# Splitting the per-head GELU and gating into two halves of eight slots, with the first diagonals of a head built a turn earlier

A Trainium2 kernel in raw Bass, reviewed for correctness before it was run.

## The reference

~~~python
import jax, jax.numpy as jnp
from jax import lax
import numpy as np
D_MODEL = 1024
BATCH = 1
SEQ = 1024
DEPTH = 1
DEC_BATCH = 8
DEC_SEQ = 1
PAST_LEN = 8192
PAGE_SIZE = 128
N_META = 16
MIX_WIDTH = D_MODEL
CONV_WIDTH = MIX_WIDTH // 2
CONV_K = 3
RWKV_WIDTH = MIX_WIDTH - CONV_WIDTH
RWKV_HEAD = 64
RWKV_HEADS = RWKV_WIDTH // RWKV_HEAD
W_LORA = 32
A_LORA = 32
G_LORA = 96
RW_COLS = 3 * RWKV_WIDTH + W_LORA + A_LORA + G_LORA
IN_COLS = 3 * CONV_WIDTH + RW_COLS
PEER_HEADS = 8
N_KEYS = 128
N_EXPERTS = N_KEYS * N_KEYS
PEER_TOPK = 16
QUERY_DIM = 256
HALF = QUERY_DIM // 2
PEER_BLOCK = 128
LN_EPS = 1e-5
GN_EPS = RWKV_HEAD * 1e-5
ALPHA = (2 * DEPTH) ** 0.25
BETA = (8 * DEPTH) ** -0.25
kernel_name = 'hymba_conv_rwkv7_peer_step'
def layer_norm(x, g, b, eps=LN_EPS):
    xf = x.astype(jnp.float32)
    m = jnp.mean(xf, axis=-1, keepdims=True)
    var = jnp.mean(jnp.square(xf - m), axis=-1, keepdims=True)
    return ((xf - m) * lax.rsqrt(var + eps) * g + b).astype(x.dtype)
def wkv_scan(state, r, w, k, v, kk, a):
    def step(s, inp):
        r_t, w_t, k_t, v_t, kk_t, a_t = inp
        sa = jnp.einsum('bhvk,bhk->bhv', s, -kk_t)
        s = (s * w_t[:, :, None, :] + sa[..., None] * (kk_t * a_t)[:, :, None, :]
             + v_t[..., None] * k_t[:, :, None, :])
        return s, jnp.einsum('bhvk,bhk->bhv', s, r_t)
    xs = tuple(jnp.moveaxis(t, 1, 0) for t in (r, w, k, v, kk, a))
    s_fin, o = lax.scan(step, state, xs)
    return jnp.moveaxis(o, 0, 1), s_fin
def short_conv_group(p_cv, conv_buf, conv_w):
    S = p_cv.shape[1]
    bg, cg, hv = jnp.split(p_cv, 3, axis=-1)
    z = cg * hv
    zp = jnp.concatenate([conv_buf.astype(z.dtype), z], axis=1)
    conv = sum(conv_w[j] * zp[:, j:j + S] for j in range(CONV_K))
    return bg * conv, zp[:, -(CONV_K - 1):]
def rwkv7_group(p_rw, prev_rw, state, mu, w0, w_up, a0, a_up, g_up, k_k, k_a, r_k, gn_g, gn_b):
    B, S, _ = p_rw.shape
    f32 = jnp.float32
    shifted = jnp.concatenate([prev_rw[:, None, :], p_rw[:, :-1]], axis=1)
    m = p_rw + (shifted - p_rw) * mu
    cuts = [RWKV_WIDTH, 2 * RWKV_WIDTH, 3 * RWKV_WIDTH, 3 * RWKV_WIDTH + W_LORA,
            3 * RWKV_WIDTH + W_LORA + A_LORA]
    r, k, v, wd, ad, gd = jnp.split(m, cuts, axis=-1)
    w_log = -jax.nn.softplus(-(w0 + jnp.tanh(wd) @ w_up).astype(f32)) - 0.5
    decay = jnp.exp(-jnp.exp(w_log))
    a = jax.nn.sigmoid((a0 + ad @ a_up).astype(f32))
    g = jax.nn.sigmoid(gd) @ g_up
    heads = lambda t: t.astype(f32).reshape(B, S, RWKV_HEADS, RWKV_HEAD)
    r, k, v, decay, a = heads(r), heads(k), heads(v), heads(decay), heads(a)
    kk = k * k_k.astype(f32).reshape(RWKV_HEADS, RWKV_HEAD)
    kk = kk / jnp.maximum(jnp.sqrt(jnp.sum(kk * kk, axis=-1, keepdims=True)), 1e-12)
    k = k * (1.0 + (a - 1.0) * k_a.astype(f32).reshape(RWKV_HEADS, RWKV_HEAD))
    o, s_new = wkv_scan(state.astype(f32), r, decay, k, v, kk, a)
    om = jnp.mean(o, axis=-1, keepdims=True)
    ov = jnp.mean(jnp.square(o - om), axis=-1, keepdims=True)
    o = ((o - om) * lax.rsqrt(ov + GN_EPS) * gn_g.reshape(RWKV_HEADS, RWKV_HEAD)
         + gn_b.reshape(RWKV_HEADS, RWKV_HEAD))
    o = o + jnp.sum(r * k * r_k.astype(f32), axis=-1, keepdims=True) * v
    y = o.reshape(B, S, RWKV_WIDTH).astype(p_rw.dtype) * g
    return y, s_new
def peer_ffn(x, w_q, sub_keys, peer_u, peer_v):
    B, S, D = x.shape
    T = B * S
    xt = x.reshape(T, D)
    q = (xt @ w_q).astype(jnp.float32).reshape(T, PEER_HEADS, 2, HALF)
    sc = jnp.einsum('thpd,hpnd->thpn', q, sub_keys.astype(jnp.float32))
    s_top, i_top = lax.top_k(sc, PEER_TOPK)
    cand = (s_top[:, :, 0, :, None] + s_top[:, :, 1, None, :]).reshape(T, PEER_HEADS, PEER_TOPK * PEER_TOPK)
    cidx = (i_top[:, :, 0, :, None] * N_KEYS + i_top[:, :, 1, None, :]).reshape(T, PEER_HEADS, PEER_TOPK * PEER_TOPK)
    best, pos = lax.top_k(cand, PEER_TOPK)
    idx = jnp.take_along_axis(cidx, pos, axis=-1).reshape(T, PEER_HEADS * PEER_TOPK)
    gate = jax.nn.softmax(best, axis=-1).reshape(T, PEER_HEADS * PEER_TOPK).astype(x.dtype)
    n_blk = -(-T // PEER_BLOCK)
    pad = n_blk * PEER_BLOCK - T
    xb = jnp.pad(xt, ((0, pad), (0, 0))).reshape(n_blk, PEER_BLOCK, D)
    ib = jnp.pad(idx, ((0, pad), (0, 0))).reshape(n_blk, PEER_BLOCK, -1)
    gb = jnp.pad(gate, ((0, pad), (0, 0))).reshape(n_blk, PEER_BLOCK, -1)
    def block(args):
        xc, ic, gc = args
        hu = jnp.einsum('tkd,td->tk', peer_u[ic], xc)
        act = jax.nn.gelu(hu, approximate=False) * gc
        return jnp.einsum('tk,tkd->td', act, peer_v[ic])
    out = lax.map(block, (xb, ib, gb)).reshape(n_blk * PEER_BLOCK, D)[:T]
    return out.reshape(B, S, D)
def decoder_layer(h, shift_prev, conv_buf, wkv, lp):
    (w_in, conv_w, mu, w0, w_up, a0, a_up, g_up, k_k, k_a, r_k, gn_g, gn_b, w_o,
     ln1_g, ln1_b, w_q, sub_keys, peer_u, peer_v, ln2_g, ln2_b) = lp
    proj = h @ w_in
    prev_rw = shift_prev.astype(h.dtype) @ w_in[:, 3 * CONV_WIDTH:]
    y_cv, conv_new = short_conv_group(proj[..., :3 * CONV_WIDTH], conv_buf, conv_w)
    y_rw, wkv_new = rwkv7_group(proj[..., 3 * CONV_WIDTH:], prev_rw, wkv, mu, w0, w_up, a0, a_up,
                                g_up, k_k, k_a, r_k, gn_g, gn_b)
    mix = jnp.concatenate([y_cv, y_rw], axis=-1) @ w_o
    h1 = layer_norm(ALPHA * h + mix, ln1_g, ln1_b)
    h2 = layer_norm(ALPHA * h1 + peer_ffn(h1, w_q, sub_keys, peer_u, peer_v), ln2_g, ln2_b)
    return h2, h[:, -1], conv_new, wkv_new
def trunk(h, shift0, conv0, wkv0, params):
    shifts, convs, wkvs = [], [], []
    for l in range(DEPTH):
        lp = tuple(p[l] for p in params)
        h, s_new, c_new, w_new = decoder_layer(h, shift0[l], conv0[l], wkv0[l], lp)
        shifts.append(s_new.astype(h.dtype))
        convs.append(c_new.astype(h.dtype))
        wkvs.append(w_new.astype(h.dtype))
    return h, jnp.stack(convs), jnp.stack(shifts), jnp.stack(wkvs)
def setup_inputs(seed: int = 0) -> dict:
    key = jax.random.key(seed)
    ks = jax.random.split(key, 32)
    f32 = jnp.float32
    nrm = lambda k, shape, s: jax.random.normal(k, shape, f32) * s
    L = DEPTH
    return {
        'x_prompt': nrm(ks[0], (BATCH, SEQ, D_MODEL), 1.0),
        'x_sample': nrm(ks[1], (DEC_BATCH, DEC_SEQ, D_MODEL), 1.0),
        'state_conv': nrm(ks[2], (L, DEC_BATCH, CONV_K - 1, CONV_WIDTH), 0.5),
        'state_shift': nrm(ks[3], (L, DEC_BATCH, D_MODEL), 1.0),
        'state_wkv': nrm(ks[4], (L, DEC_BATCH, RWKV_HEADS, RWKV_HEAD, RWKV_HEAD), 0.3),
        'meta_tokens': nrm(ks[5], (N_META, D_MODEL), 1.0),
        'ln_in_g': 1.0 + nrm(ks[6], (D_MODEL,), 0.02),
        'ln_in_b': nrm(ks[7], (D_MODEL,), 0.02),
        'w_in': nrm(ks[8], (L, D_MODEL, IN_COLS), D_MODEL ** -0.5),
        'conv_w': nrm(ks[9], (L, CONV_K, CONV_WIDTH), CONV_K ** -0.5),
        'mu': jax.random.uniform(ks[10], (L, RW_COLS), f32),
        'w0': jax.random.uniform(ks[11], (L, RWKV_WIDTH), f32, -3.0, 2.0),
        'w_up': nrm(ks[12], (L, W_LORA, RWKV_WIDTH), 0.5 * W_LORA ** -0.5),
        'a0': nrm(ks[13], (L, RWKV_WIDTH), 0.5),
        'a_up': nrm(ks[14], (L, A_LORA, RWKV_WIDTH), A_LORA ** -0.5),
        'g_up': nrm(ks[15], (L, G_LORA, RWKV_WIDTH), G_LORA ** -0.5),
        'k_k': 0.85 + nrm(ks[16], (L, RWKV_WIDTH), 0.05),
        'k_a': 1.0 + nrm(ks[17], (L, RWKV_WIDTH), 0.05),
        'r_k': nrm(ks[18], (L, RWKV_HEADS, RWKV_HEAD), 0.1),
        'gn_g': 1.0 + nrm(ks[19], (L, RWKV_WIDTH), 0.02),
        'gn_b': nrm(ks[20], (L, RWKV_WIDTH), 0.02),
        'w_o': nrm(ks[21], (L, MIX_WIDTH, D_MODEL), BETA * MIX_WIDTH ** -0.5),
        'ln1_g': 1.0 + nrm(ks[22], (L, D_MODEL), 0.02),
        'ln1_b': nrm(ks[23], (L, D_MODEL), 0.02),
        'w_q': nrm(ks[24], (L, D_MODEL, PEER_HEADS * QUERY_DIM), D_MODEL ** -0.5),
        'sub_keys': nrm(ks[25], (L, PEER_HEADS, 2, N_KEYS, HALF), HALF ** -0.5),
        'peer_u': nrm(ks[26], (L, N_EXPERTS, D_MODEL), D_MODEL ** -0.5),
        'peer_v': nrm(ks[27], (L, N_EXPERTS, D_MODEL), BETA),
        'ln2_g': 1.0 + nrm(ks[28], (L, D_MODEL), 0.02),
        'ln2_b': nrm(ks[29], (L, D_MODEL), 0.02),
    }
def reference(x_prompt, x_sample, state_conv, state_shift, state_wkv, meta_tokens, ln_in_g, ln_in_b,
              w_in, conv_w, mu, w0, w_up, a0, a_up, g_up, k_k, k_a, r_k, gn_g, gn_b, w_o,
              ln1_g, ln1_b, w_q, sub_keys, peer_u, peer_v, ln2_g, ln2_b):
    params = (w_in, conv_w, mu, w0, w_up, a0, a_up, g_up, k_k, k_a, r_k, gn_g, gn_b, w_o,
              ln1_g, ln1_b, w_q, sub_keys, peer_u, peer_v, ln2_g, ln2_b)
    dt = x_prompt.dtype
    meta = jnp.broadcast_to(meta_tokens.astype(dt)[None], (BATCH, N_META, D_MODEL))
    hp = layer_norm(jnp.concatenate([meta, x_prompt], axis=1), ln_in_g, ln_in_b)
    z_shift = jnp.zeros((DEPTH, BATCH, D_MODEL), dt)
    z_conv = jnp.zeros((DEPTH, BATCH, CONV_K - 1, CONV_WIDTH), dt)
    z_wkv = jnp.zeros((DEPTH, BATCH, RWKV_HEADS, RWKV_HEAD, RWKV_HEAD), jnp.float32)
    hp, p_conv, p_shift, p_wkv = trunk(hp, z_shift, z_conv, z_wkv, params)
    y_prompt = hp[:, N_META:]
    hs = layer_norm(x_sample, ln_in_g, ln_in_b)
    y_sample, s_conv, s_shift, s_wkv = trunk(hs, state_shift, state_conv, state_wkv, params)
    return (y_prompt, y_sample, p_conv, p_shift, p_wkv, s_conv, s_shift, s_wkv)
_drawn_inputs = setup_inputs
def setup_inputs(seed=0):
    import zlib
    import numpy as np
    out = dict(_drawn_inputs(seed))
    spreads = {}
    factors = {'k_k': 3.203, 'gn_g': 3.309, 'gn_b': 3.445, 'ln2_g': 2.708, 'ln2_b': 2.929}
    for name, (base, spread) in spreads.items():
        noise = np.random.default_rng([zlib.crc32(name.encode()), seed]).standard_normal(out[name].shape)
        drawn = base * np.exp(spread * noise) if base else spread * noise
        out[name] = __import__('jax').numpy.asarray(drawn.astype(out[name].dtype))
    for name, factor in factors.items():
        out[name] = (out[name] * factor).astype(out[name].dtype)
    return out
~~~

## The kernel before

This version passed the check below.

Parts that the change does not touch are left out, as marked.

~~~python
from contextlib import ExitStack
import math
import concourse.bass as bass
from concourse import mybir
F32 = mybir.dt.float32
U32 = mybir.dt.uint32
ALU = mybir.AluOpType
ACT = mybir.ActivationFunctionType
AX_X = mybir.AxisListType.X
P = 128
D = 1024
KT = D // P
SEQ = 1024
NS = 8
N_META = 16
CONVW = 512
RW = 512
PAIRS = RW // P
HD = 64
HEADS = 8
W_LORA = A_LORA = 32
G_LORA = 96
RW0 = 3 * CONVW
LORA0 = RW0 + 3 * RW
C_META = 2 * NS
C_PROMPT = C_META + N_META
PROJ_COLS = C_PROMPT + SEQ
COLS3 = PROJ_COLS // 3
CHUNK = 64
WKV_OFF = 32
WKV_COLS = PROJ_COLS + WKV_OFF
CHUNKS = WKV_COLS // CHUNK
LN_EPS = 1e-5
GN_EPS = HD * 1e-5
ALPHA = 2.0 ** 0.25
LOG_DECAY = math.exp(-0.5)
PEER_HEADS = 8
N_KEYS = 128
TOPK = 16
SLOTS = PEER_HEADS * TOPK
TBLOCKS = SEQ // P
HP = 2 * PEER_HEADS
RING = 8
NEG = -3.0e38
# ... lines 45 to 58 left out
def input_phase(nc, t, d):
    ctx = ExitStack()
    with ctx:
        NX = 3
        xrow = ctx.enter_context(nc.sbuf_tensor("xrow", [P, NX, D], F32))
        ln_gb = ctx.enter_context(nc.sbuf_tensor("ln_gb", [P, 2, D], F32))
        stats = ctx.enter_context(nc.sbuf_tensor("stats", [P, NX, 12], F32))
        moments = ctx.enter_context(nc.sbuf_tensor("moments", [P, NX, 2], F32))
        rstd = ctx.enter_context(nc.sbuf_tensor("rstd", [P, NX, 1], F32))
        conv_rows = ctx.enter_context(nc.sbuf_tensor("conv_rows", [2 * NS, CONVW], F32))
        key_rows = ctx.enter_context(nc.sbuf_tensor("key_rows", [N_KEYS, HP, P], F32))
        par_rows = ctx.enter_context(nc.sbuf_tensor("par_rows", [PAR_COLS, P], F32))
        turned = ctx.enter_context(nc.psum_tensor("turned", [P, 2, 512], F32))
        keys_ps = ctx.enter_context(nc.psum_tensor("keys_ps", [P, 2, 4, N_KEYS], F32))
        turned2 = ctx.enter_context(nc.psum_tensor("turned2", [P, 2, 512], F32))
        sem = lambda n: ctx.enter_context(nc.semaphore(n))
# ... lines 75 to 81 left out
        TILES = 1 + TBLOCKS
# ... lines 83 to 137 left out
        def _(dve):
# ... lines 139 to 150 left out
            for i in range(TILES):
# ... lines 152 to 154 left out
                x = xrow[0:n, s, :]
                dve.wait_ge(std_ready, i + 1)
                step(dve.reciprocal(rstd[0:n, s, :], rstd[0:n, s, :]))
                step(dve.tensor_scalar(x, x, moments[0:n, s, 0:1], rstd[0:n, s, :], ALU.subtract, ALU.mult))
# ... lines 159 to 161 left out
        def _(pe):
# ... lines 163 to 177 left out
            for c in range(4):
                last = pe.transpose(turned[:, 1, c * 16:c * 16 + 16], conv_rows[:, c * P:(c + 1) * P], t.ident[0:16, 0:16])
            pe.transpose(turned[:, 1, 64:64 + PAR_COLS], par_rows[:, :], t.ident[0:PAR_COLS, 0:PAR_COLS]).then_inc(turned_ready, 1)
            pe.wait_ge(keys_loaded, 16)
            for g in range(HP // 4):
# ... lines 183 to 188 left out
        def _(act):
            act_chain = ctx.enter_context(nc.semaphore("in_act_chain"))
            def root(i):
                s, n = i % NX, rows[i]
                act.wait_ge(var_ready, i + 1)
                act.activation(rstd[0:n, s, :], rstd[0:n, s, :], ACT.Sqrt).then_inc(std_ready, 1)
            root(0)
            for i in range(TILES):
# ... lines 197 to 200 left out
                for half in range(2):
                    buf = (turned, turned2)[half]
                    act.wait_ge(turned_ready, 2 * i + 1 + half)
                    act.activation(t.hT[:, half * 4:half * 4 + 4, c0:c0 + n],
                                   buf[:, 0, :].rearrange("p (k n) -> p k n", k=4)[:, :, 0:n], ACT.Copy).then_inc(turned_read, 1)
            act.wait_ge(turned_ready, 2 * TILES + 1)
            act.activation(t.par[:, :], turned[:, 1, 64:64 + PAR_COLS], ACT.Copy).then_inc(act_chain, 1)
            act.activation(t.conv_state[:, :, :], turned[:, 1, 0:64].rearrange("p (c n) -> p c n", c=4), ACT.Copy).then_inc(act_chain, 1)
            act.wait_ge(act_chain, 2)
            for g in range(HP // 4):
                act.wait_ge(keys_turned, g + 1)
                act.activation(t.keysT[:, 4 * g:4 * g + 4, :], keys_ps[:, g % 2, :, :], ACT.Copy).then_inc(keys_read, 1)
def project_phase(nc, t, d):
    ctx = ExitStack()
    with ctx:
        sb = lambda n, s: ctx.enter_context(nc.sbuf_tensor(n, s, F32))
        sem = lambda n: ctx.enter_context(nc.semaphore(n))
        NW = 3
        OPERANDS = ("alpha", "beta", "kappa", "rho", "vT")
# ... lines 220 to 232 left out
        jobs_ps = [ctx.enter_context(nc.psum_tensor(f"job_ps{i}", [P, 3, 512], F32)) for i in range(2)]
# ... lines 234 to 311 left out
        def _(act):
            done = signals(act)
            done(act.activation(t.samp[:, 5, 0:1, 0], t.ident[:, 0:1], ACT.Copy), act_chain)
            for i, (kind, c, _, m) in enumerate(jobs):
# ... lines 316 to 328 left out
                elif kind == "w":
# ... lines 330 to 334 left out
                    act.wait_ge(sig_ready, c + 1)
                    act.activation(t.samp[:, 5, :, c], sig[:, 0:NS], ACT.Exp, scale=-LOG_DECAY).then_inc(act_chain, 1)
                elif kind == "a":
                    if c:
# ... lines 339 to 346 left out
                elif kind == "norm":
                    act.wait_ge(csig_ready, c + 1)
                    act.activation(p_inv[:, :], csig[:, :], ACT.Exp, scale=LOG_DECAY).then_inc(p_inv_ready, 1)
                    act.activation(sig[:, :], sig[:, :], ACT.Exp, scale=-LOG_DECAY).then_inc(p_prev_ready, 1)
                    act.wait_ge(p_inv_ready, c + 1)
                    act.activation(csig[:, :], csig[:, :], ACT.Exp, scale=-LOG_DECAY).then_inc(p_cum_ready, 1)
        @block.vector
        def _(dve):
# ... lines 355 to 420 left out
class Stages:
# ... lines 422 to 426 left out
    def done_by(self, ins, name):
        assert self.names[self.emitted % len(self.names)] == name, name
        self.emitted += 1
        ins.then_inc(self.sem, 1)
    def wait(self, eng, turn, *steps):
        steps = [(x, 0) if isinstance(x, str) else x for x in steps]
        eng.wait_ge(self.sem, turn * len(self.names) + max((1 - back) * len(self.names) + self.names.index(name) + 1
                                                         for name, back in steps))
PICK_STEPS = 16
# ... lines 436 to 482 left out
def pick_tiles(nc, ctx, name):
    k = Tiles()
    k.sums = ctx.enter_context(nc.sbuf_tensor(name + "_sums", [P, TOPK, TOPK], F32))
    k.sums2 = ctx.enter_context(nc.sbuf_tensor(name + "_sums2", [P, TOPK, TOPK], F32))
    k.place = ctx.enter_context(nc.sbuf_tensor(name + "_place", [P, TOPK], U32))
    k.half = ctx.enter_context(nc.sbuf_tensor(name + "_half", [P, 2, TOPK], U32))
    k.number = ctx.enter_context(nc.sbuf_tensor(name + "_number", [P, 2, TOPK], F32))
    k.iota = ctx.enter_context(nc.sbuf_tensor(name + "_iota", [P, TOPK], F32))
# ... lines 491 to 493 left out
class Stages:
# ... lines 495 to 499 left out
    def at(self, name):
        assert self.names[self.emitted % len(self.names)] == name, name
        self.emitted += 1
        return self.sem
    def value(self, turn, *steps):
        steps = [(x, 0) if isinstance(x, str) else x for x in steps]
        return turn * len(self.names) + max((1 - back) * len(self.names) + self.names.index(name) + 1 for name, back in steps)
def steady_phase(nc, t, d):
    ctx = ExitStack()
    with ctx:
        sb = lambda n, s, dt=F32: ctx.enter_context(nc.sbuf_tensor(n, s, dt))
        sem = lambda n: ctx.enter_context(nc.semaphore(n))
        H = PEER_HEADS
        flat = lambda x: x.rearrange("p a b -> p (a b)")
        N_CONSTS = 28
        DIAG_LEAD = 2
        NW = 4
        k = pick_tiles(nc, ctx, "ep")
        u, v = t.rings[:, 0:RING, :], t.rings[:, RING:2 * RING, :]
        diag = sb("diag", [P, RING, P])
        idx = sb("idx", [P, 4, TOPK], U32)
        best, neg_max = sb("head_best", [P, 2, TOPK]), sb("neg_max", [P, 2, 1])
        ex, total = sb("head_ex", [P, 2, TOPK]), sb("head_total", [P, 2, 1])
        hu, act_v = sb("hu", [P, 2, TOPK]), sb("act_v", [P, 2, TOPK])
        res, y = sb("res", [P, D]), sb("y_rows", [P, D])
        ln2_gb, ln1_gb = sb("ln2_gb", [P, 2, D]), sb("ln1_gb", [P, 2, D])
        stats, moments, rstd = sb("ep_stats", [P, 12]), sb("ep_moments", [P, 2]), sb("ep_rstd", [P, 1])
        ops = sb("ops", [P, 5, PAIRS, P])
        al2, be2, ka2, rh2, vt2 = (ops[:, j] for j in range(5))
# ... lines 529 to 546 left out
        UNITS, N_CONV_W = 9 * PAIRS, 5
        CONV_STEPS = (3 * 4 + 5) * PAIRS
        KINDS = ("cg", "hv", "bg")
        CONV_SLOTS = 86
# ... lines 551 to 555 left out
        BH, R = NS * HEADS, 3 * NS * PAIRS
# ... lines 557 to 560 left out
        PER = P // NS
        EACH = SLOTS // PER
# ... lines 563 to 571 left out
        SAMPLE_HEADS = {(5, 2): 0, (5, 7): 1, (5, 12): 2, (6, 2): 3, (6, 7): 4, (6, 12): 5, (7, 1): 6, (7, 3): 7}
        out_ps = ctx.enter_context(nc.psum_tensor("ep_ps", [P, 2, 512], F32))
        front_ps = ctx.enter_context(nc.psum_tensor("front_ps", [P, 4, 512], F32))
        bank = [front_ps[:, i, :] for i in range(4)]
        wide_ps = front_ps[:, 0:2, :]
        x_ps = ctx.enter_context(nc.psum_tensor("x_ps", [P, 2, 512], F32))
        x = flat(x_ps[:, :, :])
        u_landed = [sem(f"u_landed{s}") for s in range(RING)]
        v_landed = [sem(f"v_landed{s}") for s in range(RING)]
        wq_loaded = [sem(f"wq_loaded{s}") for s in range(NW)]
        consts, const_loaded, ops_loaded, h_loaded = sem("st_consts"), sem("st_const_loaded"), sem("ops_loaded"), sem("h_loaded")
        x_taken, turn_chain, block_chain, start_chain = sem("x_taken"), sem("turn_chain"), sem("block_chain"), sem("start_chain")
        picked, dots, gelu_ready, act_ready, diag_ready, v_used = (
            sem("picked"), sem("dots"), sem("gelu_ready"), sem("act_ready"), sem("diag_ready"), sem("v_used"))
        exp_ready, sum_read, var_ready, std_ready, y_ready, y_stored, y_free = (
            sem("exp_ready"), sem("sum_read"), sem("ep_var"), sem("ep_std"), sem("ep_y"), sem("ep_y_stored"), sem("y_free"))
        waited_pool, waited_dve, waited_pe, waited_sp = (sem(f"waited_{e}") for e in ("pool", "dve", "pe", "sp"))
        state_turned, state_out, state_stored, h1_stored = sem("state_turned"), sem("state_out"), sem("state_stored"), sem("h1_stored")
        sample_ready = sem("sample_ready")
        state_loaded, vecs_loaded, rows_stored, samp_stored = (
            sem("samp_state_loaded"), sem("samp_vecs_loaded"), sem("samp_rows_stored"), sem("samp_stored"))
        samp_turned, samp_copied, samp_chain = sem("samp_turned"), sem("samp_copied"), sem("samp_chain")
        SAMP_STEPS = 20
        conv_w_loaded = [sem(f"conv_w_loaded{i}") for i in range(N_CONV_W)]
        conv_done, conv_read, cg_ready, conv_chain, conv_y_ready = (
            sem("conv_done"), sem("conv_read"), sem("cg_ready"), sem("conv_chain"), sem("conv_y_ready"))
        conv_stored = [sem("conv_stored0"), sem("conv_stored1")]
        samp_diff, samp_exp, samp_picked, samp_idx_stored, samp_idx_loaded, x_samp_loaded = (
# ... lines 600 to 602 left out
        HALVES = [["U", "N", "BT", "U2", "N2", "KA", "R1", "U4", "Q1", "N4", "KT", "R2", "U8", "Q2", "N8"],
                  ["VT", "R3", "Q3", "BR", "MT", "M", "KR", "M2", "Z1", "X", "Z", "SA", "S", "O"]]
        PRODUCTS = HALVES[0] + HALVES[1]
# ... lines 606 to 626 left out
        NORM = 2 * len(PRODUCTS)
        MIX_AT = (4, 5, 7, 8, 10, 11, 13, 14)
        TURN_AT, H1T_AT, QUERY_AT = NORM + 20, NORM + 21, NORM + 22
        QUERIES_OVER, TOP_LAG = 38, 3
        SCORE_SLOTS = [QUERY_AT + QUERIES_OVER * j // (HP - 1) for j in range(HP)]
        FRONT_END = SCORE_SLOTS[-1] + TOP_LAG + 1
# ... lines 633 to 687 left out
        HEAD_SCORED = [SCORE_SLOTS[1] + TOP_LAG + 1, SCORE_SLOTS[3] + TOP_LAG + 1]
# ... lines 689 to 703 left out
        def _(sp):
# ... lines 705 to 707 left out
            def load_half(half):
                cols = slice(half * CHUNK, (half + 1) * CHUNK)
                for j in range(5):
                    sp.dma_start(ops[:, j, :, cols], d["op_blocks"][0, :, j, :, cols]).then_inc(ops_loaded, 16)
            def load_ops(nb):
                src = d["op_blocks"][bass.ds(nb, 1)].rearrange("o p j c n -> (o p) j c n")
# ... lines 714 to 775 left out
            FIRST, LATER = range(NW), range(NW, HP)
# ... lines 777 to 784 left out
            def store_y(b):
                sp.wait_ge(y_ready, b + 1)
                sp.sem_inc(waited_sp, 1)
                sp.dma_start(d["y_prompt"][0, bass.ds(b * P, P), :], y[:, :]).then_inc(y_stored, 16)
                sp.wait_ge(y_stored, b * 16 + 16)
                sp.sem_inc(waited_sp, 1)
                sp.sem_inc(y_free, 1)
# ... lines 792 to 834 left out
        def _(pool):
# ... lines 836 to 889 left out
            for s in range(RING):
                gather(pool, u[:, s, :], d["peer_u"][0], idx[:, 0, s:s + 1]).then_inc(u_landed[s], 16)
            def a_turn(turn, n, nb, sums=True, dots_left=True, new_block=None, old_block=None):
                last = n == H - 1 and ending(turn)
                for s in range(TOPK):
                    own = s + RING < TOPK
                    row = (s + RING) % TOPK
                    if dots_left:
                        if row == 0 and not last:
                            pool.wait_ge(picked, turn + 2)
                        elif row == 0:
                            pool.wait_ge(samp_idx_loaded, 32)
                        pool.wait_ge(dots, turn * TOPK + s + 1)
                        pool.sem_inc(waited_pool, 1)
                        index = samp_idx[:, row:row + 1] if last and not own else idx[:, (n if own else n + 1) % 4, row:row + 1]
                        gather(pool, u[:, s % RING, :], d["peer_u"][0], index).then_inc(u_landed[s % RING], 16)
                    if sums or not own:
                        pool.wait_ge(v_used, turn * TOPK + s - RING + 1)
                        pool.sem_inc(waited_pool, 1)
                        index = idx[:, (n - 1 if own else n) % 4, row:row + 1] if own or dots_left else samp_idx[:, row:row + 1]
                        gather(pool, v[:, s % RING, :], d["peer_v"][0], index).then_inc(v_landed[s % RING], 16)
            over_turns(pool, a_turn, lambda b: None)
        @block.tensor
        def _(pe):
            def chunk_step(ci, name, dst):
                al, be, ka, rh, vt = (x[:, :, dst:dst + CHUNK] for x in (al2, be2, ka2, rh2, vt2))
                def product(name, pairs, V=(), A=()):
# ... lines 917 to 919 left out
                    V = list(V) + ([bank_read] if stages is vectors else [])
                    A = list(A) + ([bank_read] if stages is copies else [])
# ... lines 922 to 946 left out
            def norm_slot(nb, s, rows):
# ... lines 948 to 957 left out
                elif s == 2:
# ... lines 959 to 962 left out
                    for c in range(PAIRS):
                        last = pe.matmul(bank[2][:, c * P:(c + 1) * P], g_up[:, c * P:(c + 1) * P], lora[:, :], start=True, stop=True)
                    last.then_inc(front_pe.at("gate"), 1)
                elif s == 3:
                    pe.wait_ge(front_act.sem, front_act.value(nb, "square"))
# ... lines 968 to 1028 left out
            def sample_state(nb):
# ... lines 1030 to 1036 left out
                pe.matmul(bank[1][:, 0:BH], samp_o[:, :, :].rearrange("p a b -> p (a b)"), t.ident[0:BH, 0:BH],
                          start=True, stop=True).then_inc(samp_turned, 1)
            def a_turn(turn, n, nb, sums=True, dots_left=True, new_block=None, old_block=None):
                head = (n - 1) % H
                for s in range(TOPK):
                    if sums:
                        if n == 1 and s == 0:
                            pe.wait_ge(sum_read, 1 if old_block is None else old_block + 2)
                        pe.wait_ge(v_landed[s % RING], (turn * 2 + s // RING - 1) * 16)
                        pe.wait_ge(diag_ready, (turn - 1) * TOPK + s + 1)
                        for half in range(2):
                            mm = pe.matmul(out_ps[:, half, :], diag[:, s % RING, :], v[:, s % RING, half * 512:(half + 1) * 512],
# ... lines 1049 to 1056 left out
                if not dots_left:
                    pe.wait_ge(front_dve.sem, front_dve.value(TBLOCKS, f"top{HP - 1}"))
                    for e in range(EACH):
                        pe.wait_ge(v_landed[e], (turn * 2 + 1) * 16)
                        pe.wait_ge(diag_ready, turn * TOPK + e + 1)
                        for half in range(2):
                            mm = pe.matmul(wide_ps[0:NS, half, :], diag[:, e, 0:NS], v[:, e, half * 512:(half + 1) * 512],
# ... lines 1064 to 1068 left out
            for half in range(2):
                pe.transpose(bank[half][0:R, 0:P], samp[:, half * R:(half + 1) * R], t.ident[:, :]).then_inc(samp_turned, 1)
            pe.sem_inc(v_used, RING)
            pe.sem_inc(sum_read, 1)
# ... lines 1073 to 1104 left out
        def _(act):
            def chunk_step(ci, name, dst):
                copied = {"BT": be_t, "U2": u2, "N2": n2, "U4": u4, "N4": n4, "KT": ka_t, "U8": u8, "N8": n8, "VT": v_t, "MT": mt,
                          "M": m_, "M2": m2, "X": xx, "SA": sa, "O": o[:, :, dst:dst + CHUNK]}
                if name in copied:
                    act.wait_ge(products.sem, products.value(ci, name))
                    act.activation(copied[name][:, :, :], ps(name), ACT.Copy).then_inc(copies.at(reader[name][1]), 1)
            def sample_state():
                act.wait_ge(state_turned, 1)
                act.activation(flat(s_out), bank[0][:, 0:PAIRS * HD], ACT.Copy).then_inc(state_out, 1)
                act.wait_ge(samp_turned, 4)
                for hd in range(2):
                    r = slice(hd * HD, (hd + 1) * HD)
                    src = bank[1][r, 0:BH].rearrange("p (b c h) -> p h c b", b=NS, c=PAIRS)[:, hd]
                    act.activation(o[r, :, 0:NS], src, ACT.Copy).then_inc(samp_copied, 1)
            def sample_exp():
                act.wait_ge(samp_diff, 1)
                act.activation(samp_ex, samp_ex, ACT.Exp).then_inc(samp_exp, 1)
            def front_slot(nb, f):
# ... lines 1124 to 1132 left out
                elif f == NORM + 17:
                    act.wait_ge(front_dve.sem, front_dve.value(nb, "ln_var"))
                    act.activation(rs1[0:rows, :], rs1[0:rows, :], ACT.Sqrt).then_inc(front_act.at("ln_std"), 1)
                elif f == H1T_AT:
                    act.wait_ge(front_pe.sem, front_pe.value(nb, "turned"))
                    for half in range(2):
                        ins = act.activation(h1T[:, 4 * half:4 * half + 4, 0:rows],
                                             bank[half].rearrange("p (k n) -> p k n", k=4)[:, :, 0:rows], ACT.Copy)
                    ins.then_inc(front_act.at("h1T"), 1)
                for j in queries(f):
                    act.wait_ge(front_pe.sem, front_pe.value(nb, f"q{j}"))
                    act.activation(q[:, j % 2, 0:rows], bank[2 + j % 2][:, 0:rows], ACT.Copy).then_inc(front_act.at(f"q{j}"), 1)
            def exp_of(turn, par):
                act.wait_ge(picked, turn + 1)
                act.activation(ex[:, par, :], best[:, par, :], ACT.Exp, bias=neg_max[:, par, :], accum_out=total[:, par, :]).then_inc(exp_ready, 1)
            def a_turn(turn, n, nb, sums=True, dots_left=True, new_block=None, old_block=None):
                par = n % 2
                last = n == H - 1 and ending(turn)
                def diagonal(s):
                    act.wait_ge(v_used, (turn - 1) * TOPK + s + 1)
                    act.activation(diag[:, s % RING, :], t.ident[:, :], ACT.Copy, scale=act_v[:, 1 - par, s:s + 1]).then_inc(diag_ready, 1)
                for s in range(TOPK):
                    if sums:
                        if s == 0:
                            act.wait_ge(act_ready, turn)
                            for early in range(DIAG_LEAD):
                                diagonal(early)
                        if s + DIAG_LEAD < TOPK:
                            diagonal(s + DIAG_LEAD)
                    if s == 12 and not dots_left:
                        act.wait_ge(dots, turn * TOPK + EACH)
                        act.activation(samp_hu[:, :], samp_hu[:, :], ACT.Gelu).then_inc(samp_gelu, 1)
                    if s == 4 and dots_left and not last:
                        exp_of(turn + 1, 1 - par)
                    if rows_of(nb) == NS and (n, s) == (0, 0):
                        sample_state()
                    if rows_of(nb) == NS and (n, s) == (7, 4):
                        sample_exp()
                    for f in front_steps(turn, n, nb, s):
                        front_slot(nb, f)
                    if isinstance(turn, int) and turn == 0:
                        front_rest(front_slot, s)
                    if old_block is not None and s == 3:
                        finish(old_block)
                if dots_left:
                    act.wait_ge(dots, (turn + 1) * TOPK)
                    act.activation(act_v[:, par, :], hu[:, par, :], ACT.Gelu).then_inc(gelu_ready, 1)
                else:
                    act.wait_ge(act_ready, turn + 1)
                    for e in range(EACH):
                        act.wait_ge(v_used, turn * TOPK + e + 1)
                        act.activation(diag[:, e, 0:NS], by_token[:, :], ACT.Copy, scale=samp_hu[:, e:e + 1]).then_inc(diag_ready, 1)
            def finish(b):
                act.wait_ge(var_ready, b + 1)
                act.activation(rstd[:, :], rstd[:, :], ACT.Sqrt).then_inc(std_ready, 1)
            copies.start(act)
            front_act.start(act)
            for half in range(2):
                act.wait_ge(samp_turned, half + 1)
                act.activation(samp_rows[:, half, :], bank[half][0:R, 0:P], ACT.Copy).then_inc(samp_copied, 1)
            def conv_slot(n):
                unit = finished_unit(n)
                if unit is not None:
                    c, third, kind = unit_of(unit)
                    i = unit // 3
                    if kind == "cg":
                        if i >= 2:
                            act.wait_ge(conv_read, 2 * i - 3)
                        act.wait_ge(conv_done, unit + 1)
                        act.activation(conv_cg[:, i % 2, :], out_ps[:, unit % 2, 0:COLS3], ACT.Copy).then_inc(cg_ready, 1)
                before = finished_unit(n - 1) if n else None
                if before is not None and before % 3 == 2:
# ... lines 1205 to 1208 left out
            before_turns(chunk_step, conv_slot, front_slot)
            act.wait_ge(samp_turned, 3)
            act.activation(z_rows, bank[2][0:NS + 2, :], ACT.Copy).then_inc(samp_copied, 1)
            front_to_head_0(front_slot)
            front_to_head_1(front_slot)
            exp_of(0, 0)
            over_turns(act, a_turn, finish)
            act.wait_ge(samp_var, 1)
            act.activation(rs1[0:NS, :], rs1[0:NS, :], ACT.Sqrt).then_inc(samp_std, 1)
        @block.vector
        def _(dve):
            done = signals(dve)
            TURN_STEPS = 17
            BLOCK_STEPS = 8
            step = lambda ins: done(ins, start_chain)
            def wide(mask):
                return mask[:, :].unsqueeze(1).broadcast_to([P, PAIRS, CHUNK])
            def chunk_step(ci, name, dst):
                def masked(step, out, mask):
                    dve.wait_ge(products.sem, products.value(ci, name))
                    dve.tensor_tensor(out[:, :, :], ps(name), wide(mask), ALU.mult).then_inc(vectors.at(step), 1)
                def plus_eye(step, out, x, x_step):
                    dve.wait_ge(vectors.sem, vectors.value(ci, x_step))
                    dve.tensor_tensor(out[:, :, :], x[:, :, :], wide(eye), ALU.add).then_inc(vectors.at(step), 1)
                def plus(step, out, own):
# ... lines 1234 to 1260 left out
            def front_step(nb, name, ins):
                ins.then_inc(front_dve.at(name), 1)
                dve.wait_ge(front_dve.sem, front_dve.value(nb, name))
                dve.sem_inc(waited_dve, 1)
            def norm_slot(nb, s, rows):
                def per_pair(n):
# ... lines 1267 to 1291 left out
                elif s == 8:
                    front_step(nb, "plus", dve.tensor_tensor(of, of, vf, ALU.add))
                    dve.wait_ge(front_pe.sem, front_pe.value(nb, "gate"))
                    front_step(nb, "y", dve.tensor_tensor(of, bank[2], of, ALU.mult))
                elif s == 15:
# ... lines 1297 to 1311 left out
            def top16(nb, j, rows):
# ... lines 1313 to 1315 left out
                dve.wait_ge(front_pe.sem, front_pe.value(nb, f"s{j}"))
                dve.sem_inc(waited_dve, 1)
                front_step(nb, f"max{j}", dve.max(val[:, 0:8], sc))
                front_step(nb, f"place{j}", dve.max_index(place[:, 0:8], val[:, 0:8], sc))
# ... lines 1320 to 1334 left out
            def sample_pick(n, s):
# ... lines 1336 to 1341 left out
                elif (n, s) == (7, 5):
# ... lines 1343 to 1345 left out
                    done(dve.tensor_tensor(samp_ex, samp_ex, samp_total.broadcast_to([NS, H, TOPK]), ALU.mult), samp_picked)
            def pick(turn, par, head, step):
                step(pick_experts(dve, step, P, t.top_val[:, head], t.top_idx[:, head], k, best[:, par, :], idx[:, head % 4, :]))
                step(dve.tensor_scalar(neg_max[:, par, :], best[:, par, 0:1], -1.0, None, ALU.mult))
                dve.sem_inc(picked, 1)
            def pick_slot(turn, par, head, s):
                for i in range(s * PICK_STEPS // TOPK, (s + 1) * PICK_STEPS // TOPK):
                    if i == 0:
                        dve.wait_ge(exp_ready, turn + 1)
                    else:
                        dve.wait_ge(turn_chain, turn * TURN_STEPS + i)
                    dve.sem_inc(waited_dve, 1)
                    if i == PICK_STEPS - 1:
                        dve.wait_ge(v_used, turn * TOPK - TOPK + RING)
                        dve.sem_inc(waited_dve, 1)
                    pick_step(dve, i, t.top_val[:, head], t.top_idx[:, head], k, best[:, par, :], neg_max[:, par, :],
                              idx[:, head % 4, :]).then_inc(turn_chain, 1)
            def counted(sem, base):
                n = [0]
                def step(ins):
                    n[0] += 1
                    ins.then_inc(sem, 1)
                    dve.wait_ge(sem, base + n[0])
                    dve.sem_inc(waited_dve, 1)
                return step, n
            def a_turn(turn, n, nb, sums=True, dots_left=True, new_block=None, old_block=None):
# ... lines 1372 to 1376 left out
                if not dots_left:
                    dve.wait_ge(x_samp_loaded, 16 * NS)
                    for e in range(EACH):
                        dve.wait_ge(u_landed[e], (turn * 2 + 1) * 16)
                        dve.tensor_tensor_reduce(u[:, e, :], u[:, e, :], x_samp, 1.0, 0.0, ALU.mult, ALU.add,
                                                 samp_hu[:, e:e + 1]).then_inc(dots, 1)
                    dve.wait_ge(samp_gelu, 1)
                    dve.wait_ge(samp_idx_loaded, 32)
                    dve.tensor_tensor(samp_hu[:, :], samp_hu[:, :], samp_gate[:, :], ALU.mult).then_inc(act_ready, 1)
                    return
                picks = not (ending(turn) and n >= H - 2)
# ... lines 1388 to 1390 left out
                for s in range(TOPK):
                    dve.wait_ge(u_landed[s % RING], (turn * 2 + s // RING + 1) * 16)
                    dve.tensor_tensor_reduce(u[:, s % RING, :], u[:, s % RING, :], x, 1.0, 0.0, ALU.mult, ALU.add,
                                             hu[:, par, s:s + 1]).then_inc(dots, 1)
                    if rows_of(nb) == NS and (n, s) == (0, 0):
                        sample_state()
                    if rows_of(nb) == NS:
                        sample_pick(n, s)
                    for f in front_steps(turn, n, nb, s):
                        front_slot(nb, f)
                    if isinstance(turn, int) and turn == 0:
                        front_rest(front_slot, s)
                    if old_block is not None and s:
                        finish(old_block, FINISH_AT.get(s))
                    if spread:
                        pick_slot(turn, par, (n + 2) % H, s)
                step, steps = counted(turn_chain, turn * TURN_STEPS + (PICK_STEPS if spread else 0))
                if spread:
                    dve.wait_ge(turn_chain, turn * TURN_STEPS + PICK_STEPS)
                    dve.sem_inc(waited_dve, 1)
                    dve.sem_inc(picked, 1)
                dve.wait_ge(exp_ready, turn + 1)
                step(dve.reciprocal(total[:, par, :], total[:, par, :]))
                dve.wait_ge(gelu_ready, turn + 1)
                dve.scalar_tensor_tensor(out=act_v[:, par, :], in0=act_v[:, par, :], scalar=total[:, par, :], in1=ex[:, par, :],
                                         op0=ALU.mult, op1=ALU.mult).then_inc(act_ready, 1)
                if spread:
                    assert steps[0] == 1, steps
                elif picks:
                    if sums:
                        dve.wait_ge(v_used, turn * TOPK - TOPK + RING)
                        dve.sem_inc(waited_dve, 1)
                    pick(turn + 2, par, (n + 2) % H, step)
                    assert steps[0] == TURN_STEPS, steps
                else:
                    dve.sem_inc(turn_chain, TURN_STEPS - steps[0])
            def take_rows(b):
                dve.wait_ge(front_pe.sem, front_pe.value(b, "turned"))
                dve.tensor_copy(x, h[:, :]).then_inc(x_taken, 1)
                dve.wait_ge(x_taken, b + 1)
            FINISH_AT = {0: 0, 1: 1, 2: 2, 4: 3, 5: 4, 6: 5}
            FINISH_CHAIN = (0, 0, 2, 3, 5, 6)
            def finish(b, part):
                if part is None:
                    return
                step, _ = counted(block_chain, b * BLOCK_STEPS + 1 + FINISH_CHAIN[part])
                if part == 0:
                    dve.wait_ge(v_used, (b + 1) * (H * TOPK) + RING)
                    dve.wait_ge(y_free, b + 1)
                    dve.tensor_tensor(y[:, :], flat(out_ps[:, :, :]), res[:, :], ALU.add).then_inc(sum_read, 1)
                elif part == 1:
                    dve.wait_ge(sum_read, b + 2)
                    step(dve.bn_stats(stats[:, 0:6], y[:, 0:512]))
                    step(dve.bn_stats(stats[:, 6:12], y[:, 512:1024]))
                elif part == 2:
                    step(dve.bn_aggr(moments[:, :], stats[:, :]))
                    dve.tensor_scalar(rstd[:, :], moments[:, 1:2], LN_EPS, None, ALU.add).then_inc(var_ready, 1)
                elif part == 3:
                    dve.wait_ge(std_ready, b + 1)
                    step(dve.reciprocal(rstd[:, :], rstd[:, :]))
                    step(dve.tensor_scalar(y[:, :], y[:, :], moments[:, 0:1], rstd[:, :], ALU.subtract, ALU.mult))
                elif part == 4:
                    step(dve.tensor_tensor(y[:, :], y[:, :], ln2_gb[:, 0, :], ALU.mult))
                else:
                    dve.tensor_tensor(y[:, :], y[:, :], ln2_gb[:, 1, :], ALU.add).then_inc(y_ready, 1)
                    dve.sem_inc(block_chain, BLOCK_STEPS - 1 - FINISH_CHAIN[5])
            def finish_last(b):
# ... lines 1458 to 1512 left out
            over_turns(dve, a_turn, finish_last)
            dve.wait_ge(v_used, TBLOCKS * H * TOPK + EACH + RING)
            last_step = lambda ins: done(ins, samp_end)
            last_step(dve.scalar_tensor_tensor(out=y_samp, in0=h[0:NS, :], scalar=ALPHA, in1=flat(wide_ps[0:NS, :, :]), op0=ALU.mult, op1=ALU.add))
# ... lines 1517 to 1525 left out
PARAMS = ["w0", "a0", "k_k", "k_a", "r_k", "gn_g", "gn_b", "mu_r", "mu_k", "mu_v", "cw0", "cw1", "cw2"]
PAR_COLS = len(PARAMS) * PAIRS + 2
# ... lines 1528 to 1538 left out
def build(nc, d):
    t = Tiles()
    outer = ExitStack()
    with outer:
        sb = lambda n, s: outer.enter_context(nc.sbuf_tensor(n, s, F32))
        t.h_stored, t.spilled = (
            [outer.enter_context(nc.semaphore(f"{n}{i}")) for i in range(c)]
            for n, c in (("h_stored", 3), ("spilled", 2)))
        t.lora_spilled = outer.enter_context(nc.semaphore("lora_spilled"))
        t.wq_tiled = outer.enter_context(nc.semaphore("wq_tiled"))
        t.samp_state_stored = outer.enter_context(nc.semaphore("samp_state_stored"))
# ... lines 1550 to 1560 left out
        scratch = lambda n, s: nc.dram_tensor(n, s, F32, kind="Internal").ap()
# ... lines 1562 to 1567 left out
_INS = ['x_prompt', 'x_sample', 'state_conv', 'state_shift', 'state_wkv', 'meta_tokens', 'ln_in_g', 'ln_in_b',
        'w_in', 'conv_w', 'mu', 'w0', 'w_up', 'a0', 'a_up', 'g_up', 'k_k', 'k_a', 'r_k', 'gn_g', 'gn_b', 'w_o',
        'ln1_g', 'ln1_b', 'w_q', 'sub_keys', 'peer_u', 'peer_v', 'ln2_g', 'ln2_b']
_OUTS = [("y_prompt", (1, SEQ, D)), ("y_sample", (NS, 1, D)), ("new_conv_prompt", (1, 1, 2, CONVW)),
# ... lines 1572 to 1574 left out
_SCRATCH = [("h_rows", (PROJ_COLS, D), F32), ("samp_rows", (NS * PAIRS, 2, 6, HD), F32), ("h1_rows", (NS, D), F32),
            ("operands", (5, P, PAIRS, WKV_COLS), F32), ("y_conv", (P, PAIRS, PROJ_COLS), F32), ("lora_g", (G_LORA, PROJ_COLS), F32),
            ("sp_idx", (NS, SLOTS), U32), ("sp_gate", (NS, SLOTS), F32)]
def kernel(**inputs):
# ... lines 1579 to 1584 left out
    for name in _INS:
        a = _np.ascontiguousarray(inputs[name])
        arrays[f"in_{name}_dram"] = a
        tensors[name] = nc.dram_tensor(f"in_{name}_dram", a.shape, _mybir.dt.from_np(a.dtype), kind="ExternalInput").ap()
    for i, (name, shape) in enumerate(_OUTS):
        tensors[name] = nc.dram_tensor(f"out_{i}_dram", shape, _mybir.dt.float32, kind="ExternalOutput").ap()
    for name, shape, dt in _SCRATCH:
        tensors[name] = nc.dram_tensor(f"scratch_{name}", shape, dt, kind="Internal").ap()
# ... lines 1593 to 1596 left out
~~~

## The change

The steady phase used to apply GELU and the softmax gate to all sixteen experts of a head at the end of its turn, so the next turn's diagonals began only after that tail. The change does this work in two halves: slots 0 to 7 are activated at slot 8 and gated at slot 10, and slots 8 to 15 at the end of the turn. Diagonals 0 and 1 of a head can then be built in slots 14 and 15 of its own turn, which keeps the two-slot lead across the turn boundary. The reciprocal of the softmax total moves into the first half under its own semaphore, and the turn chain shrinks from 17 to 16 steps.

~~~diff
--- before.py
+++ after.py
@@ -512,8 +512,10 @@
         H = PEER_HEADS
         flat = lambda x: x.rearrange("p a b -> p (a b)")
         N_CONSTS = 28
         DIAG_LEAD = 2
+        HALF = TOPK // 2
+        GELU_AT, GATE_AT = HALF, HALF + 2
         NW = 4
         k = pick_tiles(nc, ctx, "ep")
         u, v = t.rings[:, 0:RING, :], t.rings[:, RING:2 * RING, :]
         diag = sb("diag", [P, RING, P])
@@ -582,10 +584,10 @@
         consts, const_loaded, ops_loaded, h_loaded = sem("st_consts"), sem("st_const_loaded"), sem("ops_loaded"), sem("h_loaded")
         x_taken, turn_chain, block_chain, start_chain = sem("x_taken"), sem("turn_chain"), sem("block_chain"), sem("start_chain")
         picked, dots, gelu_ready, act_ready, diag_ready, v_used = (
             sem("picked"), sem("dots"), sem("gelu_ready"), sem("act_ready"), sem("diag_ready"), sem("v_used"))
-        exp_ready, sum_read, var_ready, std_ready, y_ready, y_stored, y_free = (
-            sem("exp_ready"), sem("sum_read"), sem("ep_var"), sem("ep_std"), sem("ep_y"), sem("ep_y_stored"), sem("y_free"))
+        exp_ready, total_ready, sum_read, var_ready, std_ready, y_ready, y_stored, y_free = (
+            sem("exp_ready"), sem("total_ready"), sem("sum_read"), sem("ep_var"), sem("ep_std"), sem("ep_y"), sem("ep_y_stored"), sem("y_free"))
         waited_pool, waited_dve, waited_pe, waited_sp = (sem(f"waited_{e}") for e in ("pool", "dve", "pe", "sp"))
         state_turned, state_out, state_stored, h1_stored = sem("state_turned"), sem("state_out"), sem("state_stored"), sem("h1_stored")
         sample_ready = sem("sample_ready")
         state_loaded, vecs_loaded, rows_stored, samp_stored = (
@@ -1141,25 +1143,32 @@
                     ins.then_inc(front_act.at("h1T"), 1)
                 for j in queries(f):
                     act.wait_ge(front_pe.sem, front_pe.value(nb, f"q{j}"))
                     act.activation(q[:, j % 2, 0:rows], bank[2 + j % 2][:, 0:rows], ACT.Copy).then_inc(front_act.at(f"q{j}"), 1)
+            def gelu(turn, par, half):
+                cols = slice(half * HALF, (half + 1) * HALF)
+                act.wait_ge(dots, turn * TOPK + (half + 1) * HALF)
+                act.activation(act_v[:, par, cols], hu[:, par, cols], ACT.Gelu).then_inc(gelu_ready, 1)
             def exp_of(turn, par):
                 act.wait_ge(picked, turn + 1)
                 act.activation(ex[:, par, :], best[:, par, :], ACT.Exp, bias=neg_max[:, par, :], accum_out=total[:, par, :]).then_inc(exp_ready, 1)
             def a_turn(turn, n, nb, sums=True, dots_left=True, new_block=None, old_block=None):
                 par = n % 2
                 last = n == H - 1 and ending(turn)
                 def diagonal(s):
                     act.wait_ge(v_used, (turn - 1) * TOPK + s + 1)
-                    act.activation(diag[:, s % RING, :], t.ident[:, :], ACT.Copy, scale=act_v[:, 1 - par, s:s + 1]).then_inc(diag_ready, 1)
+                    gate = act_v[:, 1 - par, s:s + 1] if s < TOPK else act_v[:, par, s - TOPK:s - TOPK + 1]
+                    act.activation(diag[:, s % RING, :], t.ident[:, :], ACT.Copy, scale=gate).then_inc(diag_ready, 1)
                 for s in range(TOPK):
-                    if sums:
-                        if s == 0:
-                            act.wait_ge(act_ready, turn)
-                            for early in range(DIAG_LEAD):
-                                diagonal(early)
-                        if s + DIAG_LEAD < TOPK:
-                            diagonal(s + DIAG_LEAD)
+                    i = s + DIAG_LEAD
+                    if i == HALF and sums:
+                        act.wait_ge(act_ready, turn * 2)
+                    if i == TOPK and dots_left:
+                        act.wait_ge(act_ready, turn * 2 + 1)
+                    if i < TOPK and sums or i >= TOPK and dots_left:
+                        diagonal(i)
+                    if s == GELU_AT and dots_left:
+                        gelu(turn, par, 0)
                     if s == 12 and not dots_left:
                         act.wait_ge(dots, turn * TOPK + EACH)
                         act.activation(samp_hu[:, :], samp_hu[:, :], ACT.Gelu).then_inc(samp_gelu, 1)
                     if s == 4 and dots_left and not last:
@@ -1174,12 +1183,11 @@
                         front_rest(front_slot, s)
                     if old_block is not None and s == 3:
                         finish(old_block)
                 if dots_left:
-                    act.wait_ge(dots, (turn + 1) * TOPK)
-                    act.activation(act_v[:, par, :], hu[:, par, :], ACT.Gelu).then_inc(gelu_ready, 1)
+                    gelu(turn, par, 1)
                 else:
-                    act.wait_ge(act_ready, turn + 1)
+                    act.wait_ge(act_ready, turn * 2 + 1)
                     for e in range(EACH):
                         act.wait_ge(v_used, turn * TOPK + e + 1)
                         act.activation(diag[:, e, 0:NS], by_token[:, :], ACT.Copy, scale=samp_hu[:, e:e + 1]).then_inc(diag_ready, 1)
             def finish(b):
@@ -1217,9 +1225,9 @@
             act.activation(rs1[0:NS, :], rs1[0:NS, :], ACT.Sqrt).then_inc(samp_std, 1)
         @block.vector
         def _(dve):
             done = signals(dve)
-            TURN_STEPS = 17
+            TURN_STEPS = 16
             BLOCK_STEPS = 8
             step = lambda ins: done(ins, start_chain)
             def wide(mask):
                 return mask[:, :].unsqueeze(1).broadcast_to([P, PAIRS, CHUNK])
@@ -1401,30 +1409,40 @@
                     if isinstance(turn, int) and turn == 0:
                         front_rest(front_slot, s)
                     if old_block is not None and s:
                         finish(old_block, FINISH_AT.get(s))
+                    if s == GATE_AT:
+                        gates(turn, par, 0)
                     if spread:
                         pick_slot(turn, par, (n + 2) % H, s)
-                step, steps = counted(turn_chain, turn * TURN_STEPS + (PICK_STEPS if spread else 0))
                 if spread:
                     dve.wait_ge(turn_chain, turn * TURN_STEPS + PICK_STEPS)
                     dve.sem_inc(waited_dve, 1)
                     dve.sem_inc(picked, 1)
-                dve.wait_ge(exp_ready, turn + 1)
-                step(dve.reciprocal(total[:, par, :], total[:, par, :]))
-                dve.wait_ge(gelu_ready, turn + 1)
-                dve.scalar_tensor_tensor(out=act_v[:, par, :], in0=act_v[:, par, :], scalar=total[:, par, :], in1=ex[:, par, :],
-                                         op0=ALU.mult, op1=ALU.mult).then_inc(act_ready, 1)
+                gates(turn, par, 1)
                 if spread:
-                    assert steps[0] == 1, steps
-                elif picks:
+                    return
+                if picks:
                     if sums:
                         dve.wait_ge(v_used, turn * TOPK - TOPK + RING)
                         dve.sem_inc(waited_dve, 1)
+                    step, steps = counted(turn_chain, turn * TURN_STEPS)
                     pick(turn + 2, par, (n + 2) % H, step)
                     assert steps[0] == TURN_STEPS, steps
                 else:
-                    dve.sem_inc(turn_chain, TURN_STEPS - steps[0])
+                    dve.sem_inc(turn_chain, TURN_STEPS)
+            def gates(turn, par, half):
+                cols = slice(half * HALF, (half + 1) * HALF)
+                if half == 0:
+                    dve.wait_ge(exp_ready, turn + 1)
+                    dve.sem_inc(waited_dve, 1)
+                    dve.reciprocal(total[:, par, :], total[:, par, :]).then_inc(total_ready, 1)
+                    dve.wait_ge(total_ready, turn + 1)
+                    dve.sem_inc(waited_dve, 1)
+                dve.wait_ge(gelu_ready, turn * 2 + half + 1)
+                dve.sem_inc(waited_dve, 1)
+                dve.scalar_tensor_tensor(out=act_v[:, par, cols], in0=act_v[:, par, cols], scalar=total[:, par, :], in1=ex[:, par, cols],
+                                         op0=ALU.mult, op1=ALU.mult).then_inc(act_ready, 1)
             def take_rows(b):
                 dve.wait_ge(front_pe.sem, front_pe.value(b, "turned"))
                 dve.tensor_copy(x, h[:, :]).then_inc(x_taken, 1)
                 dve.wait_ge(x_taken, b + 1)
~~~

## The check

The check is the build for the chip, then a run in the instruction-level simulator with its race detector on. The run must end, and the outputs must be finite and agree with the reference within bounds. The ways it can end:

A. it passes
B. a data race: two accesses to the same memory (SBUF, PSUM or DRAM) that nothing orders, a PSUM bank conflict among them
C. a semaphore race: a wait that different increments can meet, or an increment or clear that is not ordered with a wait and can change what the wait sees
D. deadlock or hang: instructions wait on each other for ever, whether the build finds the cycle, the simulator stops, or the run times out
E. NaN or inf turns up in an output or on the way
F. wrong values: finite, but they differ from the reference by more than the check allows
G. a read of memory that was never written or still holds another tile's data, or an access out of bounds
H. the build refuses the kernel: no space, an operand or instruction that the hardware rules do not allow, or a check of the builder such as low-precision accumulation
I. the chip stops the program with an error

## The review, before the run

**Semaphore counts.** `act_ready` and `gelu_ready` now rise twice per turn.
- Gating half h of turn T waits `gelu_ready >= 2T+h+1`, which matches.
- Slot 6 (`i == HALF`) waits `act_ready >= 2T`, meaning both halves of turn T-1.
- Slot 14 (`i == TOPK`) waits `2T+1`, the first half of turn T.
- In the sample turn, the 2T earlier increments plus the `samp_gate` multiply make `turn * 2 + 1`.
- `total_ready` and `exp_ready` rise once per turn and are waited at `turn + 1`.
- `turn_chain`: a pick has 16 steps (the old 17 included the reciprocal), so 16 holds for the spread, plain and skipped forms.

**Diagonals.** They are still emitted in order: 0 and 1 at slots 14 and 15, then 2 to 15 in the next turn. PE's `diag_ready` wait of `(turn - 1) * TOPK + s + 1` therefore still names the right one. Reuse of `diag[:, 0]` for i=16 waits `v_used >= (turn-1)*16+17`. With the initial 8, that is nine sums of this turn, so PE has finished slot 8. In turn 0 it needs 1 and finds 8.

**`act_v` and `hu`.** The halves are disjoint columns. GELU half 0 waits for eight dots. Diagonals 2 to 7 read columns covered by the previous turn's `2T'+1` wait, and diagonal 8 comes directly after the `2T` wait. Rewriting by parity is ordered through `gelu_ready` and `act_ready`.

**Deadlock.** ACT slot 14 needs DVE slot 10, which needs ACT slot 8, which needs DVE dot 7. Nothing at DVE slot 10 or before needs ACT slot 14. No cycle was found.

**`ex` and `total`.** This place deserves the least trust. Both have two parity buffers.
- In turn T, slot 4, ACT runs `exp_of(turn + 1, 1 - par)`, which writes all of `ex[:, 1-par, :]` and `total[:, 1-par, :]`.
- The last readers of those buffers are the gates of turn T-1. `gates(turn, par, 1)` runs at the end of that turn and reads `total` and `ex` columns 8 to 15.

Before the change, ACT ran `act.wait_ge(act_ready, turn)` at slot 0. That put the whole of turn T-1's gating ahead of the exponential at slot 4. Now slots 0 to 5 run diagonals 2 to 7 with no new `act_ready` wait, and the `2T` wait arrives at slot 6, after the exponential. The newest value ACT has seen at slot 4 is `2(T-1)+1`, the first half only.

The other edges do not replace it:
- `exp_of` waits `picked >= turn + 2`. In a spread turn DVE executes `dve.sem_inc(picked, 1)` before `gates(turn, par, 1)`, so that increment says nothing about the second half.
- Diagonals 2 to 6 wait `v_used` up to `(T-1)*16+7`, that is (T-1)*16-1 sums, reached at PE slot 14 of turn T-1. Its V row needs Pool slot 6 of that turn, hence dot 6 only.
- `gelu_ready` runs the other way, from ACT to DVE.
- Front work can order some turns by accident, but not all. `SCORE_SLOTS` are 80, 82, 85, ... 95, 97, 100, ... If front steps follow `n*16+s`, turn n=5 starts at 80 and its first top-16 is at 83. In turn n=6 the top-16 at 98 is first needed by the score at 101, after slot 3. ACT's query copies there depend on PE but on no DVE step of that turn.

So ACT's write of `ex`/`total` and DVE's second-half read have no happens-before path. In time DVE probably reads first, since ACT has about five diagonals to build after the second GELU. The values would then be right, but a race detector that goes by ordering should report it.

**Other.** The same products are computed, so numerics are unchanged. No new PSUM access or large buffer is added. `gates` is defined after `a_turn` but before `over_turns` calls it.

Chances: A 15%, B 73%, C 5%, D 3%, E 0.5%, F 1.5%, G 0.5%, H 1%, I 0.5%.
Forecast: B

## The result

The version failed with a data race.

~~~text
RaceCondition: Single-core race (core 0)
WRITE(head_ex) without proper synchronization with prior op READ(head_ex) which is DVE instruction #647, but this WRITE is only synchronized with DVE instructions through #646.
Prior Instruction I-15450 : DVE TensorScalarPtr out=[dt.float32@act_v_set+24:[[32, 128], [1, 8]]] in=[dt.float32@act_v_set+24:[[32, 128], [1, 8]], dt.float32@head_total_set+1:[[2, 128], [1, 1]], dt.float32@head_ex_set+24:[[32, 128], [1, 8]]] op0=AluOpType.mult reverse0=False op1=AluOpType.mult reverse1=False apply_transpose=False is_tensor_scalar_addr=False is_scalar_tensor_tensor=True is_tensor_tensor_scan=False negate_second_output=False  update:S[act_ready]++1
Current Instruction I-12811 : ACT Activation wait:S[picked]>=R[Activation_tmp_12808] out=[dt.float32@head_ex_set+16:[[32, 128], [1, 16]], dt.float32@head_total_set+1:[[2, 128], [1, 1]]] in=[dt.float32@head_best_set+16:[[32, 128], [1, 16]], dt.float32@neg_max_set+1:[[2, 128], [1, 1]], 1, 0] func=ActivationFunctionType.Exp  update:S[exp_ready]++1
~~~

## The repair

A later version passed the same check. Against the failing version:

~~~diff
--- before.py
+++ after.py
@@ -1165,19 +1165,19 @@
                     if i == TOPK and dots_left:
                         act.wait_ge(act_ready, turn * 2 + 1)
                     if i < TOPK and sums or i >= TOPK and dots_left:
                         diagonal(i)
                     if s == GELU_AT and dots_left:
                         gelu(turn, par, 0)
                     if s == 12 and not dots_left:
                         act.wait_ge(dots, turn * TOPK + EACH)
                         act.activation(samp_hu[:, :], samp_hu[:, :], ACT.Gelu).then_inc(samp_gelu, 1)
-                    if s == 4 and dots_left and not last:
+                    if s == HALF - 1 and dots_left and not last:
                         exp_of(turn + 1, 1 - par)
                     if rows_of(nb) == NS and (n, s) == (0, 0):
                         sample_state()
                     if rows_of(nb) == NS and (n, s) == (7, 4):
                         sample_exp()
                     for f in front_steps(turn, n, nb, s):
                         front_slot(nb, f)
                     if isinstance(turn, int) and turn == 0:
                         front_rest(front_slot, s)
~~~

## Why

The fault lies in one wait that was split in two and moved while one writer stayed where it was. `ex` and `total` each have two parities. In turn T, ACT runs `exp_of(turn + 1, 1 - par)` at slot 4. That overwrites the parity last used by the gates of turn T-1.

Before the change, ACT executed `act.wait_ge(act_ready, turn)` at slot 0 for the diagonals. `act_ready` rose once per turn, after the whole gating. So that wait also put all reads of `ex` and `total` in turn T-1 ahead of the exponential, although it was written for `act_v`.

The change splits the gating into `gates(turn, par, 0)` and `gates(turn, par, 1)`, and `act_ready` rises twice per turn. In an ordinary turn ACT now waits for it at two places:

- `act.wait_ge(act_ready, turn * 2 + 1)` at slot 14, where `i == TOPK`;
- `act.wait_ge(act_ready, turn * 2)` at slot 6, where `i == HALF`.

At slot 4 of turn T the newest value waited for is 2(T-1)+1, the first half of turn T-1. The second half raises the count to 2T. That is asked for only at slot 6, two slots after the exponential.

The exponential's own wait does not fill the gap. `act.wait_ge(picked, turn + 1)` called for turn T+1 asks for T+2. A spread turn T-1 raises `picked` to T+2 by `dve.sem_inc(picked, 1)`, and only then calls `gates(turn, par, 1)`.

The message fits:

- The read is `head_ex_set+24` over eight columns. That is parity 1 (base 16), columns 8 to 15, so it is the second-half gate of an odd `n`.
- The write is `head_ex_set+16` over sixteen columns, the full parity-1 row, by an Exp that waits on `picked`. ACT runs it in the following even turn.
- The write is ordered "through #646" while the read is #647, so ACT's knowledge of DVE stops one short of that gate.

`head_total_set+1` appears in both instructions, so `total` is exposed in the same way.

The repair is one line: `if s == 4 and dots_left and not last:` becomes `if s == HALF - 1 and dots_left and not last:`. The exponential now runs at slot 7, after the slot-6 wait for 2T. The second gate raises `act_ready` on completion, so its reads of both buffers are finished before ACT writes. This is a real ordering edge, not a silenced check, and the later version passed.

Moving the exponential later starves nobody. DVE first needs that `exp_ready` value in turn T+1, in `pick_slot` or at `GATE_AT`. The repair holds no other line. The new `total_ready` semaphore, the column split and `TURN_STEPS = 16` stay as they were in the version that passed.

The slot-6 wait exists only under `sums`. A turn without sums relies on there being no earlier gates. `over_turns` is left out, so the pass is the evidence there. The message gives neither the trip, nor the value of `n`, nor the code line of #646.

## On a chip

The missing order is real on a chip: the page "Trainium Architecture — The Big Picture" says engines run in parallel and that unsynchronised access to the same memory is a real hazard. If the Exp landed first, the second-half gates of a head would use the exponentials and the raw total of the head two turns later. Whether timing ever lets that happen is not shown by any run.

## The review in hindsight

The review was right in letter and in place. The deciding step compared what ACT had waited for at slot 4 with what it needed: "The newest value ACT has seen at slot 4 is `2(T-1)+1`, the first half only." It then closed the substitute edges one by one, above all that `picked` is raised before the second gates in a spread turn. The tool named the same pair: a write of the whole `ex` row against a read of columns 8 to 15.

One side argument is weak. The review said DVE probably reads first because ACT has "about five diagonals to build after the second GELU". That is a margin only if DVE is not late.

If front work or the last pick step delays DVE after its last dot, ACT can finish those diagonals and stand at `act.wait_ge(picked, turn + 1)`. The increment of `picked` then releases the Exp while DVE still has to pass its `gelu_ready` wait and issue the gate. The margin is then only a few instructions. This does not affect the forecast, because the detector judges order.

## What to carry to other kernels

When a semaphore is raised more often per trip, or its wait moves to a later slot, list every instruction that used to run after the old wait, not only the consumer it was written for. Check each buffer those instructions overwrite against its last reader. A wait placed for one buffer can silently be the only order for another, as `act_ready` was for `ex` and `total`. A semaphore raised before the last read, as `picked` is here in a spread turn, cannot guard the reuse of that buffer.
